# A change to a kernel

A Trainium2 kernel in raw Bass. Each change is traced through the code before it is run; then its result is given, and at the end why.

## The inputs

From the reference program:

~~~python
D_MODEL = 2048
BATCH = 1
SEQ = 256
DEPTH = 1
DEC_BATCH = 8
DEC_SEQ = 4
PAST_LEN = 256
PAGE_SIZE = 128
N_HEADS = 16
HEAD_DIM = 64
D_ATTN = N_HEADS * HEAD_DIM
D_CONV = 1024
CONV_W = 3
D_FF = ((8 * D_MODEL // 3 + 255) // 256) * 256
Q_BLOCK = 128
RMS_EPS = 1e-6
ATTN_SCALE = HEAD_DIM ** -0.5
FORGET_BIAS_INIT = 4.0
IN_SIZES = (D_ATTN, D_ATTN, D_ATTN, N_HEADS, D_CONV, D_CONV, D_CONV, D_MODEL, D_MODEL)
N_IN = sum(IN_SIZES)
kernel_name = "fox_shortconv_gated_hybrid_step"
_drawn_inputs = setup_inputs
def setup_inputs(seed: int = 0) -> dict:
    key = jax.random.key(seed)
    ks = jax.random.split(key, 24)
    n_pages = PAST_LEN // PAGE_SIZE
    n_pool = (DEC_BATCH * n_pages * 5) // 4
    nrm = lambda k, shape, s=1.0: jax.random.normal(k, shape, jnp.float32) * s
    page_table = jax.random.permutation(ks[0], n_pool)[:DEC_BATCH * n_pages]
    page_table = page_table.reshape(DEC_BATCH, n_pages).astype(jnp.int32)
    return {
        "x_prompt": nrm(ks[1], (BATCH, SEQ, D_MODEL)),
        "x_sample": nrm(ks[2], (DEC_BATCH, DEC_SEQ, D_MODEL)),
        "cache_k": nrm(ks[3], (DEPTH, n_pool, PAGE_SIZE, N_HEADS, HEAD_DIM)),
        "cache_v": nrm(ks[4], (DEPTH, n_pool, PAGE_SIZE, N_HEADS, HEAD_DIM)),
        "cache_logf": jax.nn.log_sigmoid(FORGET_BIAS_INIT + nrm(ks[5], (DEPTH, n_pool, PAGE_SIZE, N_HEADS), 0.5)),
        "state_conv": nrm(ks[6], (DEPTH, DEC_BATCH, CONV_W - 1, D_CONV)),
        "page_table": page_table,
        "c_prompt": nrm(ks[7], (BATCH, D_MODEL)),
        "c_sample": nrm(ks[8], (DEC_BATCH, D_MODEL)),
        "w_ada": nrm(ks[9], (DEPTH, D_MODEL, 6 * D_MODEL), 0.5 * D_MODEL ** -0.5),
        "b_ada": nrm(ks[10], (DEPTH, 6 * D_MODEL), 0.02),
        "g_pre1": 1.0 + nrm(ks[11], (DEPTH, D_MODEL), 0.02),
        "w_in": nrm(ks[12], (DEPTH, D_MODEL, N_IN), D_MODEL ** -0.5),
        "b_f": FORGET_BIAS_INIT + nrm(ks[13], (DEPTH, N_HEADS), 0.5),
        "w_conv": nrm(ks[14], (DEPTH, CONV_W, D_CONV), CONV_W ** -0.5),
        "w_oa": nrm(ks[15], (DEPTH, D_ATTN, D_MODEL), D_ATTN ** -0.5),
        "w_ob": nrm(ks[16], (DEPTH, D_CONV, D_MODEL), D_CONV ** -0.5),
        "w_o": nrm(ks[17], (DEPTH, D_MODEL, D_MODEL), D_MODEL ** -0.5),
        "g_post1": 1.0 + nrm(ks[18], (DEPTH, D_MODEL), 0.02),
        "g_pre2": 1.0 + nrm(ks[19], (DEPTH, D_MODEL), 0.02),
        "w_ffn_in": nrm(ks[20], (DEPTH, D_MODEL, 2 * D_FF), D_MODEL ** -0.5),
        "w_ffn_out": nrm(ks[21], (DEPTH, D_FF, D_MODEL), D_FF ** -0.5),
        "g_post2": 1.0 + nrm(ks[22], (DEPTH, D_MODEL), 0.02),
    }
def setup_inputs(seed=0):
    import zlib
    import numpy as np
    out = dict(_drawn_inputs(seed))
    spreads = {}
    factors = {'cache_logf': 8.0, 'g_post1': 8.0, 'g_pre2': 23.221, 'g_post2': 33.091}
    for name, (base, spread) in spreads.items():
        noise = np.random.default_rng([zlib.crc32(name.encode()), seed]).standard_normal(out[name].shape)
        drawn = base * np.exp(spread * noise) if base else spread * noise
        out[name] = __import__('jax').numpy.asarray(drawn.astype(out[name].dtype))
    for name, factor in factors.items():
        out[name] = (out[name] * factor).astype(out[name].dtype)
    return out
~~~

## The kernel

This version passes the check below. Parts that the changes do not touch are left out, as marked.

~~~python
from contextlib import ExitStack, contextmanager
import numpy as np
import concourse.bass as bass
import concourse.mybir as mybir
from concourse.alu_op_type import AluOpType as ALU
F32 = mybir.dt.float32
F32R = mybir.dt.float32r
I32 = mybir.dt.int32
ACT = mybir.ActivationFunctionType
AX = mybir.AxisListType
P = 128
EPS = 1e-6
# ... lines 13 to 17 left out
MT = SN // P
class Own:
    def __init__(self, eng, sem):
        self.eng, self.sem, self.n, self.turn = eng, sem, 0, 0
    def mark(self, ins):
        ins.then_inc(self.sem, 1)
        self.n += 1
# ... lines 25 to 27 left out
    def wait(self, n=None):
        self.eng.wait_ge(self.sem, (self.n if n is None else n) + self.turn)
    @contextmanager
    def loop(self, count, per):
        start = self.n
        with self.eng.Fori(0, count) as i:
            self.turn = i * per
            yield i
            assert self.n - start == per, (self.n - start, per)
        self.turn = 0
        self.n = start + per * count
def layer(nc, x_prompt, x_sample, cache_k, cache_v, cache_logf, state_conv, page_table, c_prompt,
# ... lines 40 to 42 left out
    _, TP, D = x_prompt.shape
    SB, ST, _ = x_sample.shape
    TS = SB * ST
    NT = TP + TS
    _, POOL, PAGE, H, DH = cache_k.shape
    NPG = page_table.shape[1]
    DA = H * DH
    DC = w_conv.shape[2]
# ... lines 51 to 54 left out
    KC = DC // P
# ... lines 56 to 60 left out
    assert PAGE == P and NPG == 2 and DH == 64 and TP == 2 * P and CW == 3 and KT == 16
    assert KA == 8 and KC == 8 and NT <= 512 and KF == 11 * SK and SB == 8 and ST == 4
# ... lines 63 to 65 left out
    CB, CC = CU + DC, CU + 2 * DC
    CGA = CU + 3 * DC
    CGB = CGA + D
    HALVES = DC // SN
# ... lines 70 to 87 left out
    assert N_UCB + ROUNDS == N_QKV
# ... lines 89 to 114 left out
    assert ADA_FIRST == 2 * SK + SPARE and F_ADA == 2 and (ADA_T - SPARE) * SN == 5 * D
# ... lines 116 to 129 left out
    CT = KA // 2
    ctx = ExitStack()
    with ctx:
        def sem(name):
            return ctx.enter_context(nc.semaphore(name))
        base = -(-nc.sbuf_base // 64) * 64
        at = [base]
        def place(name, shape, dt=F32, where=None):
            size = 4 * int(np.prod(shape[1:]))
            if where is None:
                where = at[0]
                at[0] += -(-size // 32) * 32
            assert where % 32 == 0, name
            return nc.alloc_sbuf_tensor_at(name, shape, dt, offset=where)
        ident = place("ident", [P, P])
        ones = place("ones", [P, TP])
        mask_q = place("mask_q", [P, TP])
        sqr = place("sqr", [P, NT])
        vecT = place("vecT", [P, 4 * KT + CW * KC])
        bT = place("bT", [P, NMOD * KT])
        mods = place("mods", [P, NMOD * KT, NC])
        modA = place("modA", [P, KT, NC])
        modG = place("modG", [P, KT, NC])
        cT = place("cT", [P, KT, 32])
        sel = place("sel", [H, KA, 2 * ST])
        sel4 = place("sel4", [ST, 4, ST])
        c4 = place("c4", [ST, ST])
        selq = place("selq", [32 + ST, CT, 32])
        cq = place("cq", [H, TS])
        lf = place("lf", [H, NT])
        lfr = place("lfr", [P, 3, H])
        bf = place("bf", [H, 1])
        small = place("small", [P, 16])
        table = place("table", [1, SB * NPG], I32)
        ada_sb = place("ada_sb", [P, SN])
        rstd = place("rstd", [P, NT])
        lfc = place("lfc", [P, SB, NPG, H], where=at[0] - -(-4 * NT // 32) * 32)
        raw = [place(f"raw{s}", [P, SK, SN]) for s in range(RAW)]
        off_split = at[0]
        w_hi, w_lo = zip(*[(place(f"w_hi{s}", [P, SK, SN], F32R), place(f"w_lo{s}", [P, SK, SN], F32R))
                           for s in range(SPLIT)])
        xT = place("xT", [P, KT, NT])
        off_act = at[0]
        a_hi = place("a_hi", [P, KT, NT], F32R)
        a_lo = place("a_lo", [P, KT, NT], F32R)
        R = at[0]
        top = nc.sbuf_usable_end
        assert R + RAW * SK * SN * 4 + 4 * KA * NT * 4 + 4672 <= top
        B_ACT8 = KA * NT * 4
        ada = [place(f"ada{s}", [P, SK, SN], where=R + s * SK * SN * 4) for s in range(RAW)]
        o_qkv = R + RAW * SK * SN * 4
        qT = place("qT", [P, KA, NT], where=o_qkv)
        kT = place("kT", [P, KA, NT], where=o_qkv + B_ACT8)
        vT = place("vT", [P, KA, NT], where=o_qkv + 2 * B_ACT8)
        yT = place("yT", [P, KC, NT], where=o_qkv + 3 * B_ACT8)
        tail = o_qkv + 4 * B_ACT8
        sq4 = place("sq4", [P, SK, NT], where=tail)
        x_rows = place("x_rows", [P, 3, D], where=off_split)
        c_rows = place("c_rows", [NC, D], where=off_split + 3 * D * 4)
        squares = place("squares", [P, D], where=off_act)
        diag = place("diag", [P, 3, P], where=off_act + D * 4 + 1024 + DC * 4)
        c_sig = place("c_sig", [P, KT, NC], where=off_act + D * 4 + 1024 + DC * 4 + 3 * P * 4)
        assert D * 4 + 1024 + DC * 4 + 3 * P * 4 + KT * NC * 4 <= KT * NT * 4
        vec_rows = place("vec_rows", [4 * KT + CW * KC, P], where=off_act + D * 4)
        b_rows = place("b_rows", [NMOD * KT, P], where=off_act + D * 4 + 512)
        st_rows = place("st_rows", [SB * 2, DC], where=off_act + D * 4 + 1024)
        xn = [place(f"xn{j}", [P, SK, NT], where=o_qkv + j * SK * NT * 4) for j in range(2)]
        o = o_qkv
        z_p = place("z_p", [P, KC, CW - 1 + TP], where=o); o += KC * (CW - 1 + TP) * 4
        z_s = place("z_s", [P, KC, SB, CW - 1 + ST], where=o); o += KC * SB * (CW - 1 + ST) * 4
        u_t = place("u_t", [P, MT, NT], where=o); o += MT * NT * 4
        conv = place("conv", [P, MT, NT], where=o); o += MT * NT * 4
        acc_C = place("acc_C", [P, MT, NT], where=o - MT * NT * 4)
        acc_B = place("acc_B", [P, MT, NT], where=tail)
        acc_u1 = place("acc_u1", [P, MT, NT], where=o_qkv + 3 * B_ACT8)
        acc_C1 = place("acc_C1", [P, MT, NT], where=o_qkv + 3 * B_ACT8 + MT * NT * 4)
        acc_B1 = place("acc_B1", [P, MT, NT], where=o); o += MT * NT * 4
        acc_half = (u_t, acc_C, acc_B, acc_u1, acc_C1, acc_B1)
        lfz = place("lfz", [H, NT], where=o); o += NT * 4
        lfe = place("lfe", [H, NT], where=o); o += NT * 4
        st_T = place("st_T", [P, KC, SB, 2], where=o); o += KC * SB * 2 * 4
        wf = place("wf", [P, KT, H], where=o); o += KT * H * 4
        assert o <= o_qkv + 3 * B_ACT8
        z_end = place("z_end", [P, KC, 2 + 2 * SB], where=tail)
        z_rows = place("z_rows", [2 + 2 * SB, DC], where=tail + 576)
        assert tail + 576 + DC * 4 <= top
        o_hi = place("o_hi", [P, KA, NT], F32R, where=R)
        o_lo = place("o_lo", [P, KA, NT], F32R, where=R + B_ACT8)
        k_rows = place("k_rows", [P, 3, DA], where=R)
        upto = place("upto", [P, TP], where=R + 3 * DA * 4)
        after = place("after", [P, P], where=R + 3 * DA * 4 + TP * 4)
        suf = [place(f"suf{j}", [P, SB * NPG // 2, CT, 2, 4 * ST], where=x)
               for j, x in ((0, R + 3 * DA * 4 + (TP + P) * 4), (1, tail))]
        assert 3 * DA * 4 + (TP + P) * 4 + SB * NPG * P * 2 <= 2 * B_ACT8 and tail + SB * NPG * P * 2 <= top
        w = R + 2 * B_ACT8
        bias_s = place("bias_s", [P, SB, KEYS], where=w); w += SB * KEYS * 4
        q_bd = place("q_bd", [P, CT, 80], where=w); w += CT * 80 * 4
        ncum = place("ncum", [DH + H, 3 * P], F32R, where=w); w += 3 * P * 4
        pick = place("pick", [DH + H, H], F32R, where=w); w += H * 4
        newk = place("newk", [32 + ST, TS], where=w); w += TS * 4
        assert w <= o_qkv, (w, o_qkv)
        w = off_split
        KTs = [place(f"KTs{j}", [P, KA, KEYS], where=x) for j, x in ((0, w), (1, o_qkv + 2 * B_ACT8))]
        v_rows = [place("v_rows0", [P, 2, 512], where=w + KA * KEYS * 4)]
        assert KA * KEYS * 4 + 2 * 512 * 4 <= 2 * SK * SN * 4
        w = off_split + 2 * SK * SN * 4
        v_rows.append(place("v_rows1", [P, 2, 512], where=w)); w += 2 * 512 * 4
        v_new = place("v_new", [TS, DA], where=w); w += DA * 4
        pT_s = place("pT_s", [P, 3 * P], where=w); w += 3 * P * 4
        pT_p = [place(f"pT_p{j}", [P, 3 * P], where=w + j * 3 * P * 4) for j in range(2)]; w += 6 * P * 4
        s_s = place("s_s", [P, KEYS], where=w); w += KEYS * 4
        assert w <= off_split + 2 * SPLIT * SK * SN * 4, w - off_split
        w = tail
        s_p = [place(f"s_p{j}", [P, 3 * P], where=w + j * 3 * P * 4) for j in range(2)]; w += 6 * P * 4
        o_s = place("o_s", [P, 2 * P], where=w); w += 2 * P * 4
        assert w <= top
        y_hi = place("y_hi", [P, KC, NT], F32R, where=o_qkv)
        y_lo = place("y_lo", [P, KC, NT], F32R, where=o_qkv + B_ACT8)
        m_T = place("m_T", [P, KT, NT], where=o_qkv + 2 * B_ACT8)
        gate_a = place("gate_a", [P, MT, NT], where=R + 2 * B_ACT8)
        gate_b = place("gate_b", [P, MT, NT], where=R + 2 * B_ACT8 + MT * NT * 4)
        r_T = place("r_T", [P, KT, NT], where=R)
        sq4b = place("sq4b", [P, SK, NT], where=off_act + (KT - SK) * NT * 4)
        x1A = place("x1A", [P, KT, NT], where=off_act + KT * NT * 4)
        ada_o = [place(f"ada_o{s}", [P, SK, SN], where=R + KT * NT * 4 + s * SK * SN * 4) for s in range(RAW)]
        assert R + KT * NT * 4 + RAW * SK * SN * 4 <= o_qkv + 2 * B_ACT8
        ada_t = [place(f"ada_t{s}", [P, SK, SN], where=o_qkv + 2 * B_ACT8 + s * SK * SN * 4) for s in range(2)]
        ada_t += ada_o[2:4]
        assert o_qkv + 2 * B_ACT8 + 2 * SK * SN * 4 <= tail
        hid = place("hid", [P, KF, NT], where=R)
        f_T = place("f_T", [P, KT, NT], where=R + KF * NT * 4)
        assert KF * NT * 4 + KT * NT * 4 <= tail - R
        sg = place("sg", [P, MT, NT], where=tail)
        y_rows = place("y_rows", [P, 3, D], where=R)
        bank = [ctx.enter_context(nc.psum_tensor(f"bank{b}", [P, 512], F32)) for b in range(8)]
        s_c, s_rows, s_bf, s_x, s_wf, s_table, s_lfc = (sem(n) for n in (
            "c_in", "rows_in", "bf_in", "x_in", "wf_in", "table_in", "lfc_in"))
        raw_full = [sem(f"raw_full{s}") for s in range(RAW)]
        ada_full = [sem(f"ada_full{s}") for s in range(RAW)]
        ada_right = [sem(f"ada_right{s}") for s in range(RAW)]
        ada_t_full = [sem(f"ada_t_full{s}") for s in range(RAW)]
        s_out, s_kout = sem("out_done"), sem("kout_done")
        raw_turn, mm_turn, ada_turn, bank_turn = (sem(n) for n in (
            "raw_turn", "mm_turn", "ada_turn", "bank_turn"))
        hi_done = sem("hi_done")
        act_hi, act_lo = sem("act_hi"), sem("act_lo")
        consts, c_sigm, c_silu, cT_ps, cT_ready = (sem(n) for n in (
            "consts", "c_sigm", "c_silu", "cT_ps", "cT_ready"))
        rows_ps, vec_ready, x_ps = sem("rows_ps"), sem("vec_ready"), sem("x_ps")
        ada_copied, ada_T, ada_mods = (sem(n) for n in ("ada_copied", "ada_T", "ada_mods"))
        sq_done, sqr_done, ms_ps, ms_done, root_done, x1_done, x1A_done, f_done = (sem(n) for n in (
            "sq_done", "sqr_done", "ms_ps", "ms_done", "root_done", "x1_done", "x1A_done", "f_done"))
        rstd_ready, eps_done = sem("rstd_ready"), sem("eps_done")
        sumsq_done, diag_done, diag_ps = sem("sumsq_done"), sem("diag_done"), sem("diag_ps")
        x_upd, x_early, early_lo, x_act = sem("x_upd"), sem("x_early"), sem("early_lo"), sem("x_act")
        gate_done, m_done = sem("gate_done"), sem("m_done")
        f_ps, f_z, f_ln, f_lf, lfr_ps, lfr_done, cum_ps, cum_done = (sem(n) for n in (
            "f_ps", "f_z", "f_ln", "f_lf", "lfr_ps", "lfr_done", "cum_ps", "cum_done"))
        s_zout = sem("zout_done")
        fixed, newk_ready, pool_sel, sums_ready = (sem(n) for n in ("fixed", "newk_ready", "pool_sel", "sums_ready"))
        z_ready, z_ps, z_out = sem("z_ready"), sem("z_ps"), sem("z_out")
        y_made = sem("y_made")
        rowT_ps, rowT_a, rowT_d, suf_ps, suf_done, sufT_ps, sufT_done = (sem(n) for n in (
            "rowT_ps", "rowT_a", "rowT_d", "suf_ps", "suf_done", "sufT_ps", "sufT_done"))
        S_ps, S_max, S_exp, S_norm, PT_ps, PT_out, O_ps, O_hi, O_lo = (
            sem(n) for n in ("S_ps", "S_max", "S_exp", "S_norm", "PT_ps", "PT_out", "O_ps", "O_hi", "O_lo"))
        sK_ps, sK_a, sK_d, sK_new, sQ, sS_ps, sS_max, sS_exp, sS_norm, sP_ps, sP_out, sO_sb, sOT, sO_hi, sO_lo = (
            sem(n) for n in ("sK_ps", "sK_a", "sK_d", "sK_new", "sQ", "sS_ps", "sS_max", "sS_exp", "sS_norm",
                             "sP_ps", "sP_out", "sO_sb", "sOT", "sO_hi", "sO_lo"))
# ... lines 299 to 491 left out
        def _(pe):
# ... lines 493 to 534 left out
            def turn_rows_in():
                pe.wait_ge(s_rows, 16 * 7)
                nv, nb = 4 * KT + CW * KC, NMOD * KT
                pe.transpose(bank[5][:, 0:nv], vec_rows[:, :], ident[0:nv, 0:nv])
                pe.transpose(bank[5][:, P:P + nb], b_rows[:, :], ident[0:nb, 0:nb])
                for kt in range(KC):
# ... lines 541 to 646 left out
            def turn_z():
                pe.wait_ge(z_ready, 1)
                pe.wait_ge(f_z, 1)
                for kt in range(KC):
                    mm = pe.transpose(bank[6 + kt // 4][0:2 + 2 * SB, (kt % 4) * P:(kt % 4) * P + P],
                                      z_end[:, kt, :], ident[:, :])
# ... lines 653 to 965 left out
        def _(act):
# ... lines 967 to 978 left out
            act.dma_start(vec_rows[4 * KT:4 * KT + CW * KC, :],
# ... lines 980 to 1231 left out
            def mix_turn(i, last, first=False):
                for t in range(PER_MIX):
# ... lines 1234 to 1237 left out
                    if first and t == 4:
                        act.wait_ge(S_ps, 2 * SB)
                        act.wait_ge(sQ, SB)
                        for c in range(2):
                            split_act(yT, SK * c, y_hi, SK * c)
# ... lines 1243 to 1364 left out
        def _(dve):
            own = Own(dve, own_dve)
            tt, ts, stt = nc.vector.tensor_tensor, nc.vector.tensor_scalar, nc.vector.scalar_tensor_tensor
            def split_lo(n, s, buf):
                dve.wait_ge(hi_done, n + 1)
                tt(w_lo[buf][:, :, :], raw[s][:, :, :], w_hi[buf][:, :, :].bitcast(F32),
# ... lines 1371 to 1385 left out
            tt(cT[:, :, 0:NC], bank[6][:, 0:KT * NC].rearrange("p (k r) -> p k r", k=KT), c_sig[:, :, :],
               ALU.mult).then_inc(cT_ready, 1)
            def copy_rows_in():
                dve.wait_ge(rows_ps, 1)
                nv, nb = 4 * KT + CW * KC, NMOD * KT
                own.mark(nc.vector.tensor_copy(vecT[:, :], bank[5][:, 0:nv]))
                own.mark(nc.vector.tensor_copy(bT[:, :], bank[5][:, P:P + nb]))
                nc.vector.tensor_copy(st_T[:, :, :, :], bank[5][:, 2 * P:2 * P + KC * SB * 2].rearrange(
                    "p (k s t) -> p k s t", k=KC, s=SB)).then_inc(vec_ready, 1)
# ... lines 1395 to 1397 left out
            def refine_root(n):
                dve.wait_ge(root_done, n)
                own.wait()
                own.mark(tt(sq4[:, 0, :], sq4[:, 1, :], rstd[:, :], ALU.mult))
                own.wait()
                own.mark(tt(sq4[:, 0, :], sq4[:, 0, :], rstd[:, :], ALU.mult))
                own.wait()
                stt(rstd[:, :], sq4[:, 0, :], 1.5, rstd[:, :], ALU.add, ALU.mult).then_inc(rstd_ready, 1)
                dve.wait_ge(rstd_ready, n)
            def first_root():
                dve.wait_ge(sumsq_done, 4)
                ts(small[:, 0:3], small[:, 12:15], 1.0 / D, EPS, ALU.mult, ALU.add).then_inc(ms_done, 1)
                dve.wait_ge(root_done, 1)
                own.mark(tt(small[:, 6:9], small[:, 0:3], small[:, 3:6], ALU.mult))
                own.wait()
                own.mark(tt(small[:, 6:9], small[:, 6:9], small[:, 3:6], ALU.mult))
                own.wait()
                own.mark(ts(small[:, 6:9], small[:, 6:9], -0.5, 1.5, ALU.mult, ALU.add))
                own.wait()
                own.mark(tt(small[:, 6:9], small[:, 6:9], small[:, 3:6], ALU.mult))
                own.wait()
                for b in range(3):
                    ins = ts(diag[:, b, :], ident[:, :], small[:, 6 + b:7 + b], None, ALU.mult)
# ... lines 1421 to 1425 left out
            def inverse_root(n, sums):
                dve.wait_ge(ms_ps, sums)
                dve.wait_ge(ms_done, n)
                own.mark(ts(sq4[:, 1, :], bank[7][:, 0:NT], -0.5 / D, None, ALU.mult))
# ... lines 1430 to 1435 left out
            def add_bias(lo_, hi_):
                own.mark(tt(mods[:, lo_:hi_, :], mods[:, lo_:hi_, :],
                            bT[:, lo_:hi_].unsqueeze(2).broadcast_to([P, hi_ - lo_, NC]), ALU.add))
                own.wait()
            def scaled(dst, g0, part, plus, k0=0, k1=KT):
                own.mark(stt(dst[:, k0:k1, :], mods[:, part * KT + k0:part * KT + k1, :], plus,
                             vecT[:, g0 + k0:g0 + k1].unsqueeze(2).broadcast_to([P, k1 - k0, NC]), ALU.add, ALU.mult))
                own.wait()
            def split_act_lo(n, src, kt, hi, lo, kd):
                dve.wait_ge(act_hi, n + 1)
                tt(lo[:, kd:kd + SK, :], src[:, bass.ds(kt, SK), :], hi[:, kd:kd + SK, :].bitcast(F32),
                   ALU.subtract).then_inc(act_lo, 1)
            def prepare_scale(visit, c, a0=0, a1=SK):
# ... lines 1449 to 1452 left out
                for a in range(a0, a1):
                    own.mark(stt(xn[c % 2][:, a, 0:TP], xT[:, SK * c + a, 0:TP], modA[:, SK * c + a, 0:1],
                                 rstd[:, 0:TP], ALU.mult, ALU.mult))
                v = xn[c % 2][:, a0:a1, TP:NT]
                own.mark(tt(v, xT[:, k0:k1, TP:NT], rstd[:, TP:NT].unsqueeze(1).broadcast_to([P, a1 - a0, TS]),
                            ALU.mult))
                own.wait()
                v = seqs(v, a1 - a0)
                own.mark(tt(v, v, cond(modA, k0, a1 - a0), ALU.mult))
            def prepare_shift(visit, c, a0=0, a1=SK):
# ... lines 1463 to 1466 left out
                ins = tt(v, v, cond(mods, k0, a1 - a0), ALU.add)
# ... lines 1468 to 1473 left out
            def h_lo(c, h=None):
                k0 = SK * c
                for a0 in range(0, SK, PIECE) if h is None else (PIECE * h,):
# ... lines 1477 to 1480 left out
                    ins = tt(a_lo[:, k0 + a0:k0 + a0 + PIECE, TP:NT], xn[c % 2][:, a0:a0 + PIECE, TP:NT],
# ... lines 1482 to 1490 left out
            def split_round(n):
# ... lines 1492 to 1495 left out
                tt(w_lo[n % SPLIT][:, 0:HALF, :], raw[n % RAW][:, 0:HALF, :],
                   w_hi[n % SPLIT][:, 0:HALF, :].bitcast(F32), ALU.subtract).then_inc(raw_turn, 1)
            def later_round(n):
                dst = acc_half[round_of(n)[0]]
                if n in (EARLY, 2 * EARLY + 2):
                    dve.wait_ge(bank_turn, BT + MT * (G_UCB + n + 1))
                for mt in range(MT):
                    groups_done(N_UCB + n, mt)
                    tt(dst[:, mt, :], bank[mt][:, 0:NT], dst[:, mt, :], ALU.add).then_inc(bank_turn, 1)
# ... lines 1505 to 1521 left out
            prepare_scale(2, 0, HALF, SK)
            add_early(3)
            prepare_shift(3, 0, HALF, SK)
            h_lo(0, 1)
            for n in range(EARLY, 2 * EARLY):
                split_round(n)
                if n > EARLY:
                    later_round(n - 1)
            split_round(2 * EARLY)
            later_round(2 * EARLY - 1)
            split_round(2 * EARLY + 1)
            add_first(4)
            prepare_scale(4, 1)
            split_round(2 * EARLY + 2)
            add_first(5)
            prepare_shift(5, 1)
            h_lo(1)
            split_round(2 * EARLY + 3)
            for c in (1, 2):
                n = EARLY + CUT * c
                later_round(n)
                split_round(n + 2)
                later_round(n + 1)
                split_round(n + 3)
                add_first(2 * c + 4)
                later_round(n + 2)
                prepare_scale(2 * c + 4, c + 1)
                split_round(n + 4)
                later_round(n + 3)
                split_round(n + 5)
                add_first(2 * c + 5)
                prepare_shift(2 * c + 5, c + 1)
                later_round(n + 4)
                h_lo(c + 1)
                split_round(n + 6)
                later_round(n + 5)
                split_round(n + 7)
            dve.wait_ge(act_lo, 4)
            own.mark(nc.vector.memset(z_p[:, :, 0:CW - 1], 0.0))
            own.mark(nc.vector.tensor_copy(z_s[:, :, :, 0:CW - 1],
                                           st_T[:, :, :, :]))
            def make_z(half, u, C, n):
                dve.wait_ge(bank_turn, BT + MT * (G_UCB + n + 2))
                own.wait()
                for mt in range(MT):
                    kt = MT * half + mt
                    own.mark(tt(z_p[:, kt, CW - 1:CW - 1 + TP], C[:, mt, 0:TP], u[:, mt, 0:TP], ALU.mult))
                    own.mark(tt(z_s[:, kt, :, CW - 1:CW - 1 + ST], C[:, mt, TP:NT].rearrange("p (s t) -> p s t", s=SB),
                                u[:, mt, TP:NT].rearrange("p (s t) -> p s t", s=SB), ALU.mult))
                own.wait()
            def conv_taps(kt, mt, wc):
                c_p = conv[:, mt, 0:TP]
                c_s = conv[:, mt, TP:NT].rearrange("p (s t) -> p s t", s=SB)
                def z_at(tap):
                    return (z_p[:, kt, tap:tap + TP].rearrange("p a n -> p (a n)"),
                            z_s[:, kt, :, tap:tap + ST].rearrange("p a s t -> p (a s) t"))
                zp0, zs0 = z_at(0)
                own.mark(ts(c_p, zp0, wc(0), None, ALU.mult))
                own.mark(ts(c_s, zs0, wc(0), None, ALU.mult))
                for tap in (1, 2):
                    zp, zs = z_at(tap)
                    own.wait()
                    own.mark(stt(c_p, zp, wc(tap), c_p, ALU.mult, ALU.add))
                    own.mark(stt(c_s, zs, wc(tap), c_s, ALU.mult, ALU.add))
            def conv_tile(half, mt):
                kt = MT * half + mt
                conv_taps(bass.ds(kt, 1), mt, lambda tap: vecT[:, 4 * KT + tap * KC + kt:4 * KT + tap * KC + kt + 1])
            n = EARLY + 3 * CUT
            later_round(n)
            split_round(n + 2)
            later_round(n + 1)
            split_round(n + 3)
            later_round(n + 2)
            split_round(n + 4)
            add_ada(A_B1, A_B1)
            make_z(0, u_t, acc_C, n + 2)
            later_round(n + 3)
            split_round(n + 5)
            conv_tile(0, 0)
            conv_tile(0, 1)
# ... lines 1602 to 1617 stand in the diff
            for a in range(1, SK):
                own.wait()
                own.mark(tt(lfz[:, :], bank[6][32 * a:32 * a + H, 0:NT], lfz[:, :], ALU.add))
            own.wait()
            own.mark(ts(lfe[:, :], lfz[:, :], -1.0, None, ALU.mult))
            own.wait()
            tt(lfe[:, :], lfe[:, :], lfz[:, :], ALU.min).then_inc(f_z, 1)
            dve.wait_ge(f_ln, 1)
            stt(lf[:, :], lfz[:, :], 0.0, lfe[:, :], ALU.min, ALU.subtract).then_inc(f_lf, 1)
            def copy_z():
                dve.wait_ge(z_ps, 1)
                own.mark(nc.vector.tensor_copy(z_rows[:, 0:512], bank[6][0:2 + 2 * SB, :]))
                nc.vector.tensor_copy(z_rows[:, 512:DC], bank[7][0:2 + 2 * SB, :]).then_inc(z_out, 1)
            def copy_lf():
                dve.wait_ge(lfr_ps, 1)
                for b in range(3):
                    rows = min(P, NT - b * P)
                    ins = nc.vector.tensor_copy(lfr[0:rows, b, :], bank[6][0:rows, H * b:H * b + H])
                ins.then_inc(lfr_done, 1)
            def new_sums():
                lfs = lf[:, TP:NT].rearrange("p (s t) -> p s t", s=SB)
                cqs = cq[:, :].rearrange("p (s t) -> p s t", s=SB)
                own.mark(nc.vector.tensor_copy(cqs[:, :, 0:1], lfs[:, :, 0:1]))
                for t in range(1, ST):
                    own.wait()
                    own.mark(tt(cqs[:, :, t:t + 1], cqs[:, :, t - 1:t], lfs[:, :, t:t + 1], ALU.add))
                own.wait()
            def copy_sums():
                dve.wait_ge(suf_ps, 1)
                dve.wait_ge(sums_ready, 1)
                n = SB * NPG * H // 2
                for j in range(2):
                    rows = suf[j][:, :, :, 0, :].rearrange("p s c (q t) -> p (s c) q t", t=ST)
                    src = bank[7][:, n * j:n * j + n].rearrange("p (s q) -> p s q", q=4)
                    ins = nc.vector.tensor_copy(rows, src.unsqueeze(3).broadcast_to([P, n // 4, 4, ST]))
                ins.then_inc(suf_done, 1)
                dve.wait_ge(cum_ps, 1)
                own.mark(nc.vector.memset(ncum[:, :].bitcast(F32), 0.0))
                own.mark(nc.vector.tensor_copy(pick[:, :], ident[0:DH + H, 0:H]))
                own.wait()
                own.mark(nc.vector.tensor_copy(pick[DH:DH + H, :], ident[DH:DH + H, DH:DH + H]))
                for c0, c1 in ((0, 0), (P, 0), (TP, P)):
                    own.mark(ts(ncum[0:H, c0:c0 + P], bank[6][0:H, c1:c1 + P], -1.0, None, ALU.mult))
                own.wait()
                for c0, c1 in ((0, 0), (P, 0), (TP, P)):
                    own.mark(stt(ncum[DH:DH + H, c0:c0 + P], bank[6][0:H, c1:c1 + P], -1.0,
                                 ncum[0:H, c0:c0 + P].bitcast(F32), ALU.mult, ALU.subtract))
                for s in range(SB):
                    at_ = slice(PAST + ST * s, PAST + ST * s + ST)
                    own.mark(nc.vector.tensor_copy(bias_s[:, s, at_], bank[7][:, at_]))
                own.wait()
                dve.sem_inc(cum_done, 1)
            def copy_KT(s, n):
                if s >= SB:
                    return
                dve.wait_ge(sK_ps, 4 * s + n + 1)
                if s == 0:
                    groups_done(N_QKV + QKV - 2, MT - 1)
                if s == 1:
                    dve.wait_ge(rowT_ps, len(ROWS))
                if s > 1:
                    dve.wait_ge(sS_ps, s - 1)
                nc.vector.tensor_copy(KTs[s % 2][:, 4:8, (n // 2) * P:(n // 2) * P + P],
                                      bank[5][:, :].rearrange("p (f n) -> p f n", f=4)).then_inc(sK_d, 1)
            for u in range(QKV):
# ... lines 1683 to 1692 stand in the diff
                        if mt < MT - 1:
                            own.mark(ins)
                    ins.then_inc(y_made, 1)
                if u - 1 in ADA_AT:
                    ga = A_QKV + ADA_AT.index(u - 1)
                    add_ada(ga, ga)
                if u == 1:
                    copy_z()
                if u == 4:
                    copy_lf()
                    new_sums()
                if u == 19:
                    dve.wait_ge(fixed, 1)
                    ts(newk[0:H, :], cq[:, :], -1.0, None, ALU.mult).then_inc(newk_ready, 1)
                    add_bias(2 * KT, 3 * KT)
                    scaled(modG, KT, 2, 0.0)
                if u == 20:
                    copy_sums()
                    copy_row(dve, nc.vector.tensor_copy, 1)
                if u == 22:
                    copy_row(dve, nc.vector.tensor_copy, 3)
                    copy_row(dve, nc.vector.tensor_copy, 5)
            copy_KT(0, 1)
            copy_KT(0, 3)
            copy_row(dve, nc.vector.tensor_copy, 7)
            def max_head(s, j):
                if s >= SB:
                    return
                dve.wait_ge(S_ps, 2 * s + j + 1)
                if s > 0:
                    dve.wait_ge(PT_ps, 2 * s + j - 1)
                own.mark(nc.vector.tensor_tensor_reduce(
                    s_p[j][:, 0:P], bank[j][:, 0:P], mask_q[:, P:TP], 1.0, MASKED, ALU.add, ALU.max,
                    small[:, 4 * j:4 * j + 1]))
                own.mark(nc.vector.tensor_tensor_reduce(
                    s_p[j][:, P:3 * P], bank[j][:, P:3 * P], mask_q[:, :], 1.0, MASKED, ALU.add, ALU.max,
                    small[:, 4 * j + 1:4 * j + 2]))
                own.wait()
                ts(small[:, 4 * j:4 * j + 2], small[:, 4 * j:4 * j + 2], -1.0, None, ALU.mult).then_inc(S_max, 1)
            def norm_head(s, j):
                dve.wait_ge(S_exp, 2 * s + j + 1)
                own.mark(nc.vector.reciprocal(small[:, 4 * j + 2:4 * j + 4], small[:, 4 * j + 2:4 * j + 4]))
                own.wait()
                own.mark(ts(s_p[j][:, 0:P], s_p[j][:, 0:P], small[:, 4 * j + 2:4 * j + 3], None, ALU.mult))
                ts(s_p[j][:, P:3 * P], s_p[j][:, P:3 * P], small[:, 4 * j + 3:4 * j + 4], None,
                   ALU.mult).then_inc(S_norm, 1)
            def max_sample(s):
                dve.wait_ge(sS_ps, s + 1)
                if s > 0:
                    dve.wait_ge(sP_ps, s)
                else:
                    dve.wait_ge(sufT_done, 1)
                own.mark(nc.vector.tensor_tensor_reduce(
                    s_s[:, :], bank[6][:, 0:KEYS], bias_s[:, s, :], 1.0, MASKED, ALU.add, ALU.max, small[:, 8:9]))
                own.wait()
                ts(small[:, 8:9], small[:, 8:9], -1.0, None, ALU.mult).then_inc(sS_max, 1)
            def norm_sample(s):
                dve.wait_ge(sS_exp, s + 1)
                own.mark(nc.vector.reciprocal(small[:, 9:10], small[:, 9:10]))
                own.wait()
                ts(s_s[:, :], s_s[:, :], small[:, 9:10], None, ALU.mult).then_inc(sS_norm, 1)
            def pair_lo(s):
                if s < 0:
                    return
                dve.wait_ge(O_hi, s + 1)
                tt(o_lo[:, s, 0:TP], bank[3][:, 0:TP], o_hi[:, s, 0:TP].bitcast(F32), ALU.subtract).then_inc(O_lo, 1)
            def sample_lo(s):
                if s < 0:
                    return
                dve.wait_ge(sO_hi, s + 1)
                for e in range(2):
                    rows, src = sample_out(e)
                    ins = tt(sample_cols(o_lo, rows, s), src, sample_cols(o_hi, rows, s).bitcast(F32), ALU.subtract)
                ins.then_inc(sO_lo, 1)
            dve.wait_ge(s_zout, 32)
            max_head(0, 0)
            max_head(0, 1)
            max_sample(0)
            copy_row(dve, nc.vector.tensor_copy, 9)
            norm_head(0, 0)
# ... lines 1773 to 1791 left out
            def mix_turn(i, last, first=False):
                for t in range(PER_MIX):
# ... lines 1794 to 1797 left out
                    if first and t == 4:
                        for c in range(2):
                            split_act_lo(H_HI + c, yT, SK * c, y_hi, y_lo, SK * c)
                    if t == 5:
                        for mt in range(MT):
                            groups_done(n, mt)
                            tt(m_T[:, bass.ds(MT * i + mt, 1), :].rearrange("p a n -> p (a n)"), bank[mt][:, 0:NT],
                               gate_a[:, mt, :], ALU.mult).then_inc(bank_turn, 1)
# ... lines 1806 to 1808 left out
                    if t == 11:
                        for mt in range(MT):
                            groups_done(n, mt)
                            tt(gate_b[:, mt, :], bank[mt][:, 0:NT], gate_b[:, mt, :], ALU.mult).then_inc(bank_turn, 1)
                        dve.wait_ge(bank_turn, BT + MT * (G_MIX + 4 * i + 3 + 2))
                        m = m_T[:, bass.ds(MT * i, MT), :]
                        tt(m, m, gate_b[:, :, :], ALU.add).then_inc(m_done, 1)
# ... lines 1816 to 1819 left out
            def add_square(mt, squares, sums):
                dve.wait_ge(sq_done, squares)
                dve.wait_ge(sqr_done, sums)
                tt(sqr[:, :], sqr[:, :], sq4[:, mt, :], ALU.add).then_inc(sqr_done, 1)
            def gate_samples(dst, c):
                v = seqs(dst[:, SK * c:SK * c + SK, TP:NT], SK)
                own.mark(tt(v, v, cond(modG, SK * c, SK), ALU.mult))
# ... lines 1827 to 1853 left out
            def add_normed(src, done, before_last):
                def times(p):
# ... lines 1856 to 1860 left out
                    own.mark(tt(v, v, rstd[:, :].unsqueeze(1).broadcast_to([P, PIECE, NT]), ALU.mult))
# ... lines 1862 to 1864 left out
                for p in range(PIECES):
                    more = times(p + 1) if p + 1 < PIECES else None
                    own.wait(scaled_to)
                    tt(piece(xT, p), piece(xT, p), piece(src, p), ALU.add).then_inc(done, 1)
                    scaled_to = more
            def h2_lo(p):
# ... lines 1871 to 1875 left out
                ins = tt(a_lo[:, k0:k0 + PIECE, TP:NT], x1A[:, k0:k0 + PIECE, TP:NT],
# ... lines 1877 to 1885 left out
            for c in range(4):
                v = seqs(x1A[:, SK * c:SK * c + SK, TP:NT], SK)
                own.mark(tt(v, seqs(xT[:, SK * c:SK * c + SK, TP:NT], SK), cond(modA, SK * c, SK), ALU.mult))
            inverse_root(3, M_X1 + PIECES)
            own.wait()
            def h2_times_rstd(p):
# ... lines 1892 to 1894 left out
                own.mark(tt(v, v, rstd[:, :].unsqueeze(1).broadcast_to([P, PIECE, NT]), ALU.mult))
                own.wait()
                v = x1A[:, k0:k0 + PIECE, TP:NT].rearrange("p k (s t) -> p k s t", s=SB)
                tt(v, v, mods[:, 3 * KT + k0:3 * KT + k0 + PIECE, 1:NC].unsqueeze(3).broadcast_to(
# ... lines 1899 to 1904 left out
            def f1_turn(i, first=False, last=False, ga=None):
                for t in range(PER_F1):
# ... lines 1907 to 1920 left out
                    if t == 3:
                        for mt in range(MT):
                            dve.wait_ge(gate_done, MT * i + mt + 1)
                            tt(sg[:, mt, :], bank[mt][:, 0:NT], sg[:, mt, :], ALU.mult).then_inc(bank_turn, 1)
# ... lines 1925 to 1927 left out
                    if t == 7:
                        for mt in range(MT):
                            groups_done(n, mt)
                            tt(hid[:, bass.ds(MT * i + mt, 1), :].rearrange("p a n -> p (a n)"),
                               bank[mt][:, 0:NT], sg[:, mt, :], ALU.mult).then_inc(bank_turn, 1)
# ... lines 1933 to 2051 left out
def kernel(**inputs):
# ... lines 2053 to 2061 left out
    SB, ST, _ = arrays["in_x_sample"].shape
    L, _, _, H, DH = arrays["in_cache_k"].shape
    _, _, CP, DC = arrays["in_state_conv"].shape
    outs = [(B, T, D), (SB, ST, D), (L, B, T, H, DH), (L, B, T, H, DH), (L, B, T, H), (L, B, CP, DC),
            (L, SB, ST, H, DH), (L, SB, ST, H, DH), (L, SB, ST, H), (L, SB, CP, DC)]
# ... lines 2067 to 2071 left out
~~~

## The check

Each version is built for the chip and then run in the instruction-level simulator with its race detector on. The run must end, and the outputs must be finite and agree with the reference within bounds. A version can fail by a data race, a semaphore race, a deadlock, NaN or inf, wrong values, a read of memory that it has not written, or a refusal by the build. The simulator fills memory that was never written with NaN and refuses most reads of bytes that still belong to an earlier tile.

## Change 1, to the kernel above

~~~diff
--- before.py
+++ after.py
@@ -1602,16 +1602,10 @@
             later_round(n + 4)
             split_round(n + 6)
             make_z(1, acc_u1, acc_C1, n + 4)
-            later_round(n + 5)
-            conv_tile(0, 2)
-            conv_tile(0, 3)
-            own.wait()
-            for mt in range(MT):
-                own.mark(tt(yT[:, mt, :], acc_B[:, mt, :], conv[:, mt, :], ALU.mult))
-            own.wait()
             own.mark(nc.vector.tensor_copy(z_end[:, :, 0:2], z_p[:, :, TP:TP + 2]))
             nc.vector.tensor_copy(z_end[:, :, 2:2 + 2 * SB].rearrange("p k (s t) -> p k s t", s=SB),
                                   z_s[:, :, :, ST:ST + 2]).then_inc(z_ready, 1)
+            later_round(n + 5)
             dve.wait_ge(s_bf, 16)
             dve.wait_ge(f_ps, 1)
             own.mark(ts(lfz[:, :], bank[6][0:H, 0:NT], bf[:, 0:1], None, ALU.add))
@@ -1683,10 +1677,17 @@
                 n = N_QKV + u
                 if u < QKV - 1:
                     split_lo(n + 1, (u + 1) % RAW, (u + 1) % SPLIT)
-                if u < 2:
-                    conv_tile(1, 2 * u)
-                    conv_tile(1, 2 * u + 1)
-                if u == 2:
+                if u == 0:
+                    conv_tile(0, 2)
+                    conv_tile(0, 3)
+                    own.wait()
+                    for mt in range(MT):
+                        own.mark(tt(yT[:, mt, :], acc_B[:, mt, :], conv[:, mt, :], ALU.mult))
+                    own.wait()
+                if 1 <= u <= 2:
+                    conv_tile(1, 2 * u - 2)
+                    conv_tile(1, 2 * u - 1)
+                if u == 3:
                     own.wait()
                     for mt in range(MT):
                         ins = tt(yT[:, MT + mt, :], acc_B1[:, mt, :], conv[:, mt, :], ALU.mult)
~~~

### Trace

1. The diff, hunk by hunk.
Hunk 1a removes `conv_tile(0, 2)`, `conv_tile(0, 3)` and the four products `yT[:, mt, :] = acc_B * conv`, with two `own.wait()`, from before the z_end copies. It touches conv, z_p, z_s, yT, acc_B.
Hunk 1b moves `later_round(n + 5)` from before the z_end copies to after them. It touches banks 0 to 3, one `acc_half` buffer and bank_turn.
Hunk 2 puts the removed block at `u == 0` of the QKV loop, moves the half 1 tiles from u = 0, 1 to u = 1, 2, and moves the y_made products from u = 2 to u = 3.

2. Sizes. NT = 256 + 32 = 288. D_FF = 5632, so KF = 44 and SK = 4. The kernel splits a DC of 1024 into two halves and conv_tile uses mt 0 to 3, so MT = 4. KC = 8, KA = 8, SB = 8. B_ACT8 = 8 * 288 * 4 = 9216 bytes. One accumulator `[P, MT, NT]` is 4608 bytes.

3. Tile indices in hunk 2. At u = 1 the calls are `conv_tile(1, 0)` and `(1, 1)`; at u = 2 they are `(1, 2)` and `(1, 3)`. At u = 0 the calls are `(0, 2)` and `(0, 3)`. With (0, 0) and (0, 1) made earlier, all eight tiles are made once. At u = 3 the product reads conv 0 to 3 of half 1 after `own.wait()`. The coverage is complete.

4. Can half 1 overwrite conv before half 0 is consumed? `conv` is a single four-tile buffer. The half 0 products stand at u = 0 and are followed by `own.wait()`; the first half 1 tile stands at u = 1. Program order plus that wait close it.

5. Does moving the products past other writers harm conv or yT? acc_C sits at `o - MT * NT * 4`, the same bytes as conv. It was last needed by `make_z(0, u_t, acc_C, n + 2)`, before conv_tile(0, 0). yT lies on acc_u1 (tiles 0 to 3) and acc_C1 (tiles 4 to 7). Both are consumed by `make_z(1, acc_u1, acc_C1, n + 4)`, whose closing `own.wait()` precedes the products. No harm there.

6. What lies on acc_B? `acc_B = place("acc_B", [P, MT, NT], where=tail)` covers tail + 0 to tail + 4608. `z_end = place("z_end", [P, KC, 2 + 2 * SB], where=tail)` has 8 * 18 = 144 floats, tail + 0 to tail + 576. `z_rows` covers tail + 576 to tail + 4672. Thus z_end is the first 576 bytes of acc_B in each partition, namely acc_B[:, 0, 0:144], and z_rows overlaps the rest.

7. Question: are the acc_B bytes consumed before z_end is written? Old order: the four products read acc_B, `own.wait()` follows, then `tensor_copy(z_end[:, :, 0:2], ...)` and the second copy write tail to tail + 576. New order: `make_z(1, ...)`, then both z_end copies at once, and only at u = 0 `tt(yT[:, mt, :], acc_B[:, mt, :], conv[:, mt, :], ALU.mult)`.
By hand for mt = 0: columns 0 to 143 of acc_B hold z_end data when read. Column 0 holds z_p[:, 0, 256], column 1 holds z_p[:, 0, 257], columns 2 to 17 hold the sixteen sample end values of kt 0, column 18 begins kt 1, and so on to kt 7 at columns 126 to 143.
So yT[:, 0, 0:144] becomes conv times stray z values in place of conv times the B projection. Columns 144 to 287 and mt = 1 to 3 keep their B values.

8. Could a later write put acc_B back? The only accumulation left between the copies and the read is `later_round(n + 5)`. It does `tt(dst[:, mt, :], bank[mt][:, 0:NT], dst[:, mt, :], ALU.add)`, a sum into dst. `round_of` is left out, but the order of `acc_half` puts acc_B1 last. Even if dst were acc_B, the add would start from the overwritten contents, so it would not restore the old partial sum, and it would also spoil z_end. Either reading leaves the result wrong.

9. Is the overlap also an unordered access? All these accesses are on one engine. The products at u = 0 follow `conv_tile(0, 2)` and `(0, 3)` and several own waits on marks made after the z_end copies. The Trainium skill's VectorE page says that a semaphore or one intervening DVE op each remove the stale read it measured for a same-engine read-after-write. The second copy increments z_ready rather than own, but many waited DVE ops, including the lfz sums, follow it on a strict FIFO engine. In addition `dve.wait_ge(f_ln, 1)` follows f_z. This makes a reported race unlikely; the order is definite and wrong.
PE only reads z_end in `turn_z` after `z_ready`, and the products only read too, so those do not conflict.

10. z_rows against acc_B. `copy_z()` at u = 1 writes tail + 576 onward. The products at u = 0 end with `own.wait()`, so those bytes are read first. That pair closes on the wait; the z_end pair has no such protection, since the write is already in the past.

11. z_p and z_s against qT. z_p is 8 * 258 * 4 = 8256 bytes from o_qkv, under qT. Conv for kt 4 to 7 now runs up to u = 2, one turn later. D_ATTN over 512 columns with four K chunks would give the first q group at u = 3. The evacuation and its waits, perhaps on y_made, are left out. No conflict can be shown from printed lines.

12. Can the late y_made hang the machine? At u = 3 the products need `own.wait()`, acc_B1 and conv, all DVE local, behind `split_lo` for the next round. The waiting side is left out. With y_made one turn later, no cycle is visible in the printed lines.

13. Finite or NaN? z_end is fully written from z_p and z_s, made by make_z with finite products. The stray values are finite, of ordinary projection-product size. All bytes are initialised and no shape or dtype is changed, so the build has nothing new to refuse.

14. Effect. yT[:, 0, 0:144] is split into y_hi and y_lo by mix_turn and multiplied with w_ob. All 128 partitions of chunk 0, for prompt tokens 0 to 143, are wrong by order one: an eighth of the conv branch. This goes through the mix into the prompt output, where g_post1 is scaled up by 8.

15. Weighing. The certain fault on every schedule is acc_B being overwritten by z_end before its products. A race report over the same bytes, or over qT in the hidden lines, is only possible. The forecast is a run that ends with finite, wrong prompt outputs.

Verdict before the run: it gives wrong values (chance of passing: 3 in 100).

### Result

The version read memory that it had not written, or went out of bounds.

~~~text
RuntimeError: Attempt to read data for sbuf tensor acc_B_107 (id: 64) accessed memory that's potentially conflicting with
  - z_end_115 (line 143, 
~~~

## Trying a fix

Steps 6 and 7 found this fault: the refused read of acc_B_107 (id 64) is the product at `u == 0`, and z_end_115 (line 143, where the message is cut) owns its bytes. A repair must give `z_end` dead bytes; `u_t` is free after `make_z(0, ...)`.

~~~diff
--- before.py
+++ after.py
@@ -211,5 +211,5 @@
         wf = place("wf", [P, KT, H], where=o); o += KT * H * 4
         assert o <= o_qkv + 3 * B_ACT8
-        z_end = place("z_end", [P, KC, 2 + 2 * SB], where=tail)
+        z_end = place("z_end", [P, KC, 2 + 2 * SB], where=o_qkv + KC * (CW - 1 + TP) * 4 + KC * SB * (CW - 1 + ST) * 4)
         z_rows = place("z_rows", [2 + 2 * SB, DC], where=tail + 576)
         assert tail + 576 + DC * 4 <= top
~~~

The new start is o_qkv + 9792, a multiple of 32, and 576 bytes fit in the 4608 of `u_t`. `copy_z` still writes `z_rows` after the products and their wait. Those bytes later belong to `kT`; its left-out writer likely waits for `y_made`, which follows `z_ps`. The remaining risk is that hidden writer, and one that reaches `z_p` under `qT` before the later convolution tiles. Passing is more likely than not. Chance of passing: 77 in 100.

The patched version passed the check.

The pass confirms that `z_end` over dead `u_t` bytes lets `acc_B` last until its products; the patched version was not run on a chip. It cures the fault and gives up no part of the change. "the refused read" is likely the `mt = 0` product: the message names no line for it, and `later_round(n + 5)` would read `acc_B` first if the left-out `round_of` gave it that `dst`. The cause is the same for both reads. The wait before `kT` is written was a guess at left-out lines, and so is any wait before `qT` is written; only the pass speaks for them. That a repair "must give `z_end` dead bytes" is too strong: with both `z_end` copies behind the products, `acc_B` would also be read first. That repair was not run, and it makes `z_ready` later, so it rests on where the left-out lines wait for `z_ready`.

## Why change 1 failed

The rule is the stated check: most reads, under the old name, of bytes that now belong to another tensor are refused. Before the change, the products and an `own.wait()` stood before the two copies into `z_end`, and that order protected the shared bytes.

A chip would be harmed (not run): by the code's own addresses, half the columns of one chunk of `conv` would be multiplied by the `z` values that `z_end` holds, in place of the B projection. This takes `later_round(n + 5)` to add into another buffer than `acc_B`, which the left-out `round_of` decides.

The trace in hindsight. The cause was found in steps 6 and 7, with correct sizes and order, but the failure was classed wrongly. Step 13 says "All bytes are initialised and no shape or dtype is changed, so the build has nothing new to refuse." That sentence is not wrong about unwritten memory or the build, but it did not apply the other half of the check's text: the simulator "refuses most reads of bytes that still belong to an earlier tile". Here the bytes were last written as `z_end` and read as `acc_B`, so that rule stops the run before any output can be compared. The two placements at `tail`, already quoted in step 6, and the new order in step 7 were enough to show it.

Step 15 and the verdict then forecast the wrong failure, "a run that ends with finite, wrong prompt outputs". The run ended at the read. The wrong values of steps 7 and 14 describe what unguarded memory would give, not what this check reports first.

The patched version changes the place of `z_end` and nothing else, and it passes. That bears out steps 4, 5 and 10 on the order of the products.

To carry over. When a change moves a read of a tensor past a write to another tensor, compare the byte ranges of the two, whether or not they start at the same offset. If the write took bytes that are read later under the old name, with no write under that name in between, this simulator refuses most such reads, before any wrong value is compared.
